# A change to a kernel

A Trainium2 kernel in Tile. Each change is traced through the code before it is run; then its result is given, and at the end why.

## The inputs

From the reference program:

~~~python
D_MODEL = 1024
BATCH = 1
SEQ = 256
DEPTH = 2
GRID_W = 64
CTX_LEN = 256
N_AB = (DEPTH + 1) // 2
N_C = DEPTH // 2
F32 = jnp.float32
EPS = 1e-6
HY_D = 768
HY_ORDER = 2
HY_EMB = 33
HY_BANDS = (HY_EMB - 1) // 2
HY_FILT = 64
HY_CONV = 3
HY_DECAY_SHORT = 0.3
HY_DECAY_LONG = 1.5
HY_TARGET = 1e-2
S5_D = 256
S5_GROUP = 16
S5_GROUPS = S5_D // S5_GROUP
S5_STATE = 64
S5_DT_MIN = 1e-3
S5_DT_MAX = 1e-1
C_HEADS = 8
C_HEAD_DIM = 128
C_D = C_HEADS * C_HEAD_DIM
C_CHUNK = 64
MOE_GROUPS = 4
MOE_EPG = 8
MOE_TOPK = 2
MOE_HIDDEN = 256
kernel_name = 'hyena_s5_hgrn2_hmoe_prefix_trunk'
~~~

## The kernel

This version passes the check below. Parts that the changes do not touch are left out, as marked.

~~~python
import math
from contextlib import ExitStack
import numpy as np
import concourse.bass as bass
import concourse.tile as tile
from concourse import mybir
from concourse._compat import with_exitstack
F32 = mybir.dt.float32
F32R = mybir.dt.float32r
I32 = mybir.dt.int32
U8 = mybir.dt.uint8
AF = mybir.ActivationFunctionType
ALU = mybir.AluOpType
AX = mybir.AxisListType
# ... lines 15 to 21 stand in the diff
T = 512
HY = 768
NG = HY // 256
EPS = 1e-6
MAGIC = 12582912.0
# ... lines 27 to 40 left out
def constants():
# ... lines 42 to 44 left out
    sel = np.zeros((P, 4, P), f32)
    for j in range(4):
        sel[32 * j, j, :] = 1.0
    f = np.arange(P)
    dft = np.zeros((P, 8, P), np.float64)
    for par in range(2):
        tt = 2 * np.arange(P) + par
        ang = np.pi * (2 * f[None, :] + 1) * tt[:, None] / 512.0
        dft[:, 0 + par, :] = np.cos(ang)
        dft[:, 2 + par, :] = np.sin(ang)
# ... lines 55 to 61 stand in the diff
    mk = [(sh[:, None] // (2 * h) == sh[None, :] // (2 * h)) & (sh[:, None] // h != sh[None, :] // h)
          for h in (1, 2, 4, 8, 16, 32, 64)]
    c['k_mask'] = np.ascontiguousarray(np.stack(mk, axis=1).astype(f32))
    L = 256
    pos = np.arange(L, dtype=f32)
    t = pos / f32(max(L - 1, 1))
    w = (f32(2.0 * math.pi) * pos / f32(L)).astype(f32)
    bands = np.linspace(1e-4, 15, 16, dtype=f32)
# ... lines 70 to 72 left out
    deltas = np.abs(np.linspace(math.log(1e-2) / 1.5, math.log(1e-2) / 0.3, HY, dtype=f32))
    win = np.exp(-t[:, None] * deltas).astype(f32)
    c['k_win'] = np.ascontiguousarray(np.stack([win[0::2], win[1::2]], axis=1))
    return c
class Env:
    def __init__(self, ctx, tc, a, out, dbg, stop):
        nc = tc.nc
        self.ctx, self.tc, self.nc, self.a, self.out = ctx, tc, nc, a, out
# ... lines 81 to 86 stand in the diff
        return self.tc.high_priority(n)
    def dump(self, name, ap):
        if self.dbg is not None:
            self.dbg(name, ap)
    def done(self, name):
        return self.stop == name
    def psum(self, stack, side=None, **tags):
        pool = stack.enter_context(self.tc.tile_pool(name="ps_" + "_".join(tags), bufs=1, side=side, space=PSUM, reuse_waits="tile"))
        for t, (n, bufs) in tags.items():
            self.pp[t] = (pool, n, bufs)
    def bank(self, tag):
        pool, n, bufs = self.pp[tag]
        return pool.tile([P, 512] if n == 1 else [P, n, 512], F32, tag=tag, name=f"{tag}_t", bufs=bufs)
    def mm(self, o, l, r, st, sp):
        self.TE.matmul(o, l, r, start=st, stop=sp)
    def tr(self, o, i):
        k = i.shape[0]
        self.TE.transpose(o, i, self.ident[:k, :k])
    def act(self, o, i, f, **k):
        self.S.activation(o, i, f, **k)
    def copy(self, o, i, e=None):
        (e or self.V).tensor_copy(o, i)
    def tt(self, o, x, y, op, e=None):
        (e or self.V).tensor_tensor(o, x, y, op=op)
    def stt(self, o, x, s, y, op0, op1):
        self.V.scalar_tensor_tensor(o, x, s, y, op0=op0, op1=op1)
    def ts(self, o, x, s1, op0, s2=None, op1=None, e=None):
        if op1 is None:
            (e or self.V).tensor_scalar(o, x, s1, None, op0=op0)
# ... lines 116 to 124 stand in the diff
    shape[axis] = n
    return v.to_broadcast(shape)
def split_w(E, w, k0, nk, e=None):
    hi = E.wsp.tile([P, KD, P], F32R, tag="whi", name="whi")
    lo = E.wsp.tile([P, KD, P], F32R, tag="wlo", name="wlo")
    sl = slice(k0, k0 + nk)
    with E.first():
        E.act(hi[:, sl], w, AF.Copy)
        E.tt(lo[:, sl], w, hi[:, sl].bitcast(F32), SUB, e)
    return hi, lo
def mm3(E, o, w, h, ks, n0=0, n=T):
    last = len(ks) - 1
    for i, k in enumerate(ks):
        E.mm(o, w[0][:, k, :], h[0][:, k, n0:n0 + n], i == 0, False)
        E.mm(o, w[0][:, k, :], h[1][:, k, n0:n0 + n], False, False)
        E.mm(o, w[1][:, k, :], h[0][:, k, n0:n0 + n], False, i == last)
def boot(E, bp, prepare):
    a, V, SY = E.a, E.V, E.SY
    pers = E.pers
    spec = [
        ('c', a['c'].rearrange("o (k p) -> (o k) p", p=P)),
        ('cc', a['c_ctx'].rearrange("(k p) -> k p", p=P)),
        ('n1', a['norm1_g'].rearrange("l (k p) -> (l k) p", p=P)),
        ('mb', a['mod_b'].rearrange("l (k p) -> (l k) p", p=P)),
        ('cw', a['hy_conv_w'].rearrange("o w (k p) -> (o w k) p", p=P)),
        ('cb', a['hy_conv_b'].rearrange("o (k p) -> (o k) p", p=P)),
# ... lines 151 to 157 stand in the diff
    groups, n = [[]], 0
    for nm, ap in spec:
        r = ap.shape[0]
        if n + r > P:
            groups.append([])
            n = 0
# ... lines 164 to 174 stand in the diff
    E.xT = pers.tile([P, KD, T], F32, name="xT")
    E.sc = pers.tile([P, KD, 32], F32, name="sc")
    V.memset(E.sc, 0.0)
    def rows(gi):
        rt = bp.tile([P, P], F32, name=f"rows{gi}")
        for nm, ap, r0, r in groups[gi]:
            SY.dma_start(rt[r0:r0 + r, :], ap)
            E.prm[nm] = pt[:, gi, r0:r0 + r]
        return rt[:r0 + r], gi
    def columns(rt, gi):
        n = rt.shape[0]
        b = E.bank("s5")
        E.tr(b[:, :n], rt)
        E.copy(pt[:, gi, :n], b[:, :n])
    E.mw = [E.wload(a['mod_w'][0][:, 0:512], "mw0_0")]
# ... lines 190 to 197 left out
    later = []
# ... lines 199 to 202 left out
    for k in range(KD):
        b = E.bank("s5")
        for j in range(4):
            E.tr(b[:, j * P:(j + 1) * P], x_sb[:, j, k * P:(k + 1) * P])
        if k % 2:
            E.copy(E.xT[:, k, :], b)
        else:
            E.act(E.xT[:, k, :], b, AF.Copy)
    def rest():
# ... lines 212 to 233 stand in the diff
    for _ in range(3):
        E.tt(t, r, r, MUL)
        E.stt(t, t, -0.5, v, MUL, MUL)
        E.stt(r, t, 1.5, r, ADD, MUL)
def rstd_tail(E, b, q4, count, pool, tag):
    rs = pool.tile([P, 128], F32, name="rs")
    v = pool.tile([P, 128], F32, name="rv")
    E.ts(v[:, :q4], b[:, :q4], 1.0 / count, MUL, EPS, ADD)
    rsqrt(E, rs[:, :q4], v[:, :q4], pool.tile([P, 128], F32, name="rt")[:, :q4])
    b2 = E.bank(tag)
# ... lines 244 to 271 stand in the diff
        nm = pool.tile([P, KD, T], F32, tag="x", name="nm")
        for k in range(KD):
            with E.first():
                E.tt(nm[:, k, :n], src[:, k, :n], rb[:, :n], MUL)
    def modulate(hh, g, mT):
        with E.first():
            A = pool.tile([P, 2, KD], F32, name="A")
            for r in range(2):
                E.stt(A[:, r, :], mT[:, r, 8:16], 1.0, g, ADD, MUL)
            for k in range(KD):
                t = nm[:, k]
                for r in range(n // TL):
                    sl = slice(r * TL, (r + 1) * TL)
# ... lines 285 to 288 left out
def reduce_angle(E, r, arg, kf, e_clamp=True):
# ... lines 290 to 294 left out
def filter_net(E, hdn2, fl):
    a, SY = E.a, E.SY
# ... lines 297 to 303 left out
    for i, nm in enumerate(('hy_fb1', 'hy_ff1', 'hy_fb2', 'hy_ff2')):
# ... lines 305 to 307 left out
    fp = fl.tile([64, 4], F32, name="fp")
# ... lines 309 to 322 left out
def cmul(E, o, x, y, t, e=None, conj=False):
# ... lines 324 to 332 left out
def exp_exact(E, out, x, pool, n):
    f = lambda nm: pool.tile([P, n], F32, name=nm)
    xc, kf, r, q = f("ex_x"), f("ex_k"), f("ex_r"), f("ex_q")
    E.ts(xc, x, 88.0, ALU.min, -87.0, ALU.max)
    E.ts(kf, xc, LOG2E, MUL, MAGIC, ADD)
    E.ts(kf, kf, MAGIC, SUB)
    E.stt(r, kf, -LN2_HI, xc, MUL, ADD)
    E.stt(r, kf, -LN2_LO, r, MUL, ADD)
    E.ts(q, r, 1.0 / 5040, MUL)
    for d in (720, 120, 24, 6, 2, 1):
        E.stt(q, q, 1.0 / d, r, ADD, MUL)
    E.ts(q, q, 1.0, ADD)
    E.ts(kf, kf, 127.0, ADD, 8388608.0, MUL)
    ki = pool.tile([P, n], I32, name="ex_i")
    E.copy(ki, kf)
    E.tt(out, q, ki.bitcast(F32), MUL)
# ... lines 349 to 362 left out
    for _ in range(2):
# ... lines 364 to 366 left out
def s5_tables(E, o, tp):
    a, V, SY, G = E.a, E.V, E.SY, E.G
# ... lines 369 to 374 left out
    with E.nc.allow_non_contiguous_dma(reason="32 values"):
# ... lines 376 to 402 left out
    den, q = t16("den"), t16("q")
# ... lines 404 to 413 left out
    for r, nm in enumerate(('s5_b_re', 's5_b_im')):
# ... lines 415 to 427 left out
    for r, nm in enumerate(('s5_c_re', 's5_c_im')):
# ... lines 429 to 447 left out
    for _ in range(3):
# ... lines 449 to 466 left out
def s5_quarter_tables(E, o, q, hp, tp):
    G = E.G
# ... lines 469 to 481 left out
    be = lambda v: [bcast(z, 2, 8) for z in v]
# ... lines 483 to 498 left out
    for g2 in range(2):
        b, b2 = E.bank("s5"), E.bank("s5")
# ... lines 501 to 513 left out
def s5_prepare(E, o, sp):
    SY, G = E.SY, E.G
# ... lines 516 to 529 left out
def s5_mixer(E, o, hT, ycat, w_u, sp, ws):
# ... lines 531 to 539 left out
    with E.pool("s5g", 1, "right") as gp:
# ... lines 541 to 549 left out
        for m in range(2):
            sg = gp.tile([P, 512], F32, name="sg")
# ... lines 552 to 576 left out
def s5_quarter(E, o, qi, U, ud, y, Gm, Hm, Km, wp):
    V = E.V
# ... lines 579 to 599 left out
    sc = wp.tile([P, 2, 4, 64], F32, tag="pq", name="sc")
# ... lines 601 to 610 left out
    for r in range(2):
        op = SUB if r else ADD
        E.tt(prev[0:64, r], tA[0:64, r, :, 0:64], tB[0:64, 1 - r, :, 0:64], op)
        for s in range(2):
            sl = slice(32 * s, 32 * s + 32)
# ... lines 616 to 639 left out
def hyena_spectra(E, u, hdn2, kp, tp):
    V, G = E.V, E.G
    fw3 = tp.tile([64, 2, 2, P], F32, tag="fw3", name="fw3")
    win = tp.tile([P, 2, P], F32, tag="win", name="win")
    sl = slice(u * P, (u + 1) * P)
# ... lines 645 to 657 left out
    sq = hw.rearrange("p o a d c -> p (o a d) c")
# ... lines 659 to 663 left out
    nv = kp.tile([P, 5, 2], F32, tag="nv", name="nv")
    n2, rn, t, bn, sc = (nv[:, i] for i in range(5))
# ... lines 666 to 681 left out
    v4 = lambda x: x.rearrange("p (c o n) -> p o c n", c=2, o=2)
# ... lines 683 to 718 left out
        E.act(y, b, AF.Identity, scale=cw[:, 18 + ct:19 + ct], bias=cb[:, ct:ct + 1])
# ... lines 720 to 723 left out
    for nm, w, c0 in (("v", wv, 12), ("x1", wx1, 0)):
# ... lines 725 to 737 left out
def hyena_unit(E, u, K, sc, zv, x1, ycat, wp):
# ... lines 739 to 749 left out
    for s in range(2):
        E.stt(yc[:, s], bv[:, s], sc, yc[:, s], MUL, MUL)
def layer0_mixer(E):
    class O:
        pass
    o = O()
# ... lines 756 to 762 stand in the diff
    with ExitStack() as l0:
        E.psum(l0, "left", **{"in": (1, 2), "tr": (1, 1)})
        pl = l0.enter_context(E.pool("p_l0", 1))
        ycat = pl.tile([P, KD, T], F32, name="ycat")
        hdn2 = pl.tile([64, 256], F32, name="hdn2")
        s5s = ExitStack()
        E.psum(s5s, "right", s5=(1, 5))
        p_h = l0.enter_context(E.pool("p_h", 1))
        hT = [p_h.tile([P, KD, T], F32R, tag=f"h{i}", name=f"h0_{i}") for i in range(2)]
        E.wsp = l0.enter_context(E.pool("wsp", 2))
# ... lines 773 to 788 left out
        E.s5h = 1
# ... lines 790 to 802 left out
        with hys, E.pool("hyzb", 2, "right") as zb, E.pool("hyk", 2, "right") as kp, E.pool("hyt", 1, "right") as tp, \
# ... lines 804 to 813 left out
            mods = iter([(0, q) for q in range(8, 12)] + [(1, q) for q in range(8)])
# ... lines 815 to 826 left out
            def out_proj(ks):
                for k in ks:
                    E.act(yh[0][:, k], ycat[:, k], AF.Copy)
                    E.tt(yh[1][:, k], ycat[:, k], yh[0][:, k].bitcast(F32), SUB, E.G)
                for i in range(8):
                    b = E.bank("in")
                    w = wo[i // 4][:, ks[0]:ks[-1] + 1, (i % 4) * P:(i % 4 + 1) * P]
                    mm3(E, b, split_w(E, w, ks[0], len(ks), E.G), yh, ks)
                    for r in range(2):
                        sl = slice(r * TL, (r + 1) * TL)
                        E.stt(E.xT[:, i, sl], b[:, sl], E.mT[0][:, r, 16 + i:17 + i], E.xT[:, i, sl], MUL, ADD)
            wo = [E.wload(E.a['ab_w_out'][0][:, q * 512:(q + 1) * 512], f"wo{q}") for q in range(2)]
            out_proj((4, 5, 6, 7))
            out_proj((0, 1))
# ... lines 841 to 914 stand in the diff
    wgt = a['moe_w_gate'][l].rearrange("g e (k p) n -> (g e) p k n", p=P)
    wup = a['moe_w_up'][l].rearrange("g e (k p) n -> (g e) p k n", p=P)
# ... lines 917 to 925 stand in the diff
            b = E.bank("ga")
            for kk in range(2):
                k = 2 * k2 + kk
                for j in range(nt):
                    for hi, src in enumerate((hh, hl)):
                        E.mm(b[:, kk * 256:(kk + 1) * 256], src[:, j, k * P:(k + 1) * P], OHm[:, j, :],
                             j == 0 and hi == 0, j == nt - 1 and hi == 1)
            E.act(Xe[:, 2 * k2:2 * k2 + 2].rearrange("p k s -> p (k s)"), b, AF.Copy)
        for pi in range(2):
# ... lines 935 to 941 stand in the diff
                w = E.wdr.tile([P, 2, D], F32, tag="wd", name="wd")
                SY.dma_start(w, wdn[ex])
                Wd.append(w)
            pg = E.bank("pg")
            for k in range(KD):
                for e in range(2):
                    E.mm(pg[64 * e:64 * e + 64, :], Xe[:, k, (2 * pi + e) * 64:(2 * pi + e) * 64 + 64], W[e][:, k, :],
                         k == 0, k == KD - 1)
            sg = mp.tile([P, 256], F32, tag="sg", name="sg", bufs=2)
# ... lines 951 to 956 left out
            ex = 4 * eb + 2 * pi
# ... lines 958 to 981 left out
            if len(batch) == 2:
                for k in range(KD):
                    b = E.bank("sc")
                    for i, (yh, yl, OT) in enumerate(batch):
                        E.mm(b[:, :n], yh[:, k * P:(k + 1) * P], OT[:, :n], i == 0, False)
                        E.mm(b[:, :n], yl[:, k * P:(k + 1) * P], OT[:, :n], False, i == 1)
                    for r in range(n // TL):
                        sl = slice(r * TL, (r + 1) * TL)
                        E.stt(E.xT[:, k, sl], b[:, sl], mT[:, r, 40 + k:41 + k], E.xT[:, k, sl], MUL, ADD)
                batch = []
# ... lines 992 to 1018 stand in the diff
        with E.pool("moe", 1) as mp, ExitStack() as pst:
            E.psum(pst, ga=(1, 2), pg=(1, 1), ht=(1, 1), py=(2, 1), sc=(1, 2))
            moe_experts(E, l, nt, mT, key, gate, hh, hl, mp)
            np_rv = E.nc.values_load(npass[0:1, 0:1], min_val=0, max_val=7)
            with E.tc.For_i(0, np_rv, 1):
                E.ts(key, key, 64.0, SUB)
                moe_experts(E, l, nt, mT, key, gate, hh, hl, mp)
NH = 2
# ... lines 1027 to 1038 stand in the diff
    sg = gp.tile([P, DS], F32, name="sgm")
    q = gp.tile([P, DS], F32, name="q")
    fcv = [FC[:, 0, 0:DS], FC[:, 1, 1:DS + 1]]
# ... lines 1042 to 1077 stand in the diff
    for i in range(2 * NH):
        E.mm(b[:, i * P:(i + 1) * P], X.rearrange("p h t -> p (h t)")[:, i * P:(i + 1) * P], q[:, i * P:(i + 1) * P], True, True)
    E.act(att[:, :, 0, :], b.rearrange("p (i t) -> p i t", t=P), AF.Copy)
    E.tt(QA, FL, bcast(qv, 1, 2), MUL)
    Pr = FL.rearrange("p d h t -> p d (h t)")
    for li in range(8):
        h = 1 << li
        nb = DS // h
        if li < 7:
            X = wp.tile([P, DS], F32, tag="X", name="X")
# ... lines 1088 to 1094 left out
        else:
            b = E.bank("at")
            for i in range(NH):
                E.mm(b[:, 2 * i * P:(2 * i + 1) * P], KL[:, 0, i, 0:P], QA[:, 1, i, P:TL], True, True)
                E.mm(b[:, (2 * i + 1) * P:(2 * i + 2) * P], KL[:, 1, i, P:TL], QA[:, 0, i, 0:P], True, True)
            E.act(att[:, :, 1, :], b.rearrange("p (i t) -> p i t", t=P), AF.Copy)
        qu = strided(QA, 0, [DS + h, 2], [2 * h, nb // 2], [1, h])
        E.tt(qu, qu, strided(Pr, 1, [nb - 1, 2], [2, nb // 2], [0, h]), MUL)
# ... lines 1103 to 1113 stand in the diff
            for d in range(2):
                E.mm(b[:, i * TL:(i + 1) * TL], KC[:, d, i * TL + x * P:i * TL + (x + 1) * P], QA[:, 1 - d, i, :], d == 0, d == 1)
        E.act(attc[:, x, :], b, AF.Copy)
    b = E.bank("at")
    for i in range(NH):
        for x in range(2):
            E.mm(b[:, i * TL:(i + 1) * TL], v[:, 2 + x, i * P:(i + 1) * P], attc[:, x, i * TL:(i + 1) * TL], x == 0, False)
        for c in range(2):
            vv = v[:, c, i * P:(i + 1) * P]
# ... lines 1123 to 1130 stand in the diff
    for j in range(4):
        E.mm(b[32 * j:32 * j + 32, :P], E.ones[:, :32], sq[:, j * P:(j + 1) * P], True, True)
    rb = rstd_tail(E, b, P, P, wp, "at")
    E.dump(f"o1_{G}", o)
# ... lines 1135 to 1141 stand in the diff
    E.dump('mT1', mT)
# ... lines 1143 to 1152 stand in the diff
            SY.dma_start(mf, a['k_mask'])
            E.copy(masks, mf)
        delta = pl.tile([P, DS], F32, name="delta")
        V.memset(delta, 0.0)
        V.memset(delta[:, 0:1], 1.0)
        V.memset(delta[:, TL:TL + 1], 1.0)
        lb = pl.tile([P, 2, 8], F32, name="lb")
        oml = pl.tile([P, 2, 8], F32, name="oml")
        with E.pool("lbp", 1) as lp:
            x4 = E.prm['lb'].rearrange("p (d l k) -> p l d k", d=2, l=2)
            mx = lp.tile([P, 2, 8], F32, name="mx")
            e2 = lp.tile([P, 2, 2, 8], F32, name="e2")
            d2 = lp.tile([P, 2, 2, 8], F32, name="d2")
            E.tt(mx, x4[:, 0], x4[:, 1], ALU.max)
            for r in range(2):
                E.tt(d2[:, r], x4[:, r], mx, SUB)
            exp_exact(E, e2.rearrange("p l d k -> p (l d k)"), d2.rearrange("p l d k -> p (l d k)"), lp, 32)
            E.tt(mx, e2[:, 0], e2[:, 1], ADD)
            V.reciprocal(mx, mx)
            E.tt(lb, e2[:, 1], mx, MUL)
# ... lines 1173 to 1241 stand in the diff
    nc = _bacc.Bacc("TRN2", target_bir_lowering=False, num_devices=1)
    arrays, aps = {}, {}
    given = {name: np.ascontiguousarray(inputs[name]) for name in _INS}
    given.update(constants())
    for name, arr in given.items():
        arrays[f"in_{name}_dram"] = arr
        aps[name] = nc.dram_tensor(f"in_{name}_dram", arr.shape, mybir.dt.from_np(arr.dtype), kind="ExternalInput").ap()
# ... lines 1249 to 1253 left out
~~~

## The check

Each version is built for the chip and then run in the instruction-level simulator with its race detector on. The run must end, and the outputs must be finite and agree with the reference within bounds. A version can fail by a data race, a semaphore race, a deadlock, NaN or inf, wrong values, a read of memory that it has not written, or a refusal by the build. The simulator fills memory that was never written with NaN and refuses most reads of bytes that still belong to an earlier tile. Tile gives a tile its slot at its first write; tiles of one tag take their slots in the order in which the code first writes them, while other ready work may be reordered; a deadlock over slots is found when the kernel is built.

## Change 1, to the kernel above

~~~diff
--- before.py
+++ after.py
@@ -15,7 +15,7 @@
 PSUM = bass.MemoryType.PSUM
 ADD, SUB, MUL = ALU.add, ALU.subtract, ALU.mult
 P = 128
-TCARGS = dict(schedule_with_timeline_sim=True)
+TCARGS = dict()
 D = 1024
 KD = D // P
 TL = 256
@@ -55,7 +55,7 @@
         dft[:, 4 + par, :] = np.cos(ang).T / 256.0
         dft[:, 6 + par, :] = np.sin(ang).T / 256.0
     strict = (np.arange(P)[:, None] < np.arange(P)[None, :]).astype(f32)
-    iota = np.broadcast_to(np.arange(64, dtype=f32), (P, 64))
+    iota = np.broadcast_to(np.concatenate([np.arange(1, 65), np.arange(8, 0, -1)]).astype(f32), (P, 72))
     c['k_sq'] = np.concatenate([ident, sel.reshape(P, 512), strict, iota], axis=1)
     c['k_dft'] = dft.astype(f32)
     sh = np.arange(P)
@@ -81,6 +81,7 @@
         self.V, self.S, self.G, self.TE, self.SY = nc.vector, nc.scalar, nc.gpsimd, nc.tensor, nc.sync
         self.dbg, self.stop = dbg, stop
         self.pp = {}
+        self.sqp = None
     def pool(self, name, bufs=1, side=None):
         return self.tc.tile_pool(name=name, bufs=bufs, side=side, reuse_waits="tile")
     def first(self, n=None):
@@ -116,9 +117,11 @@
         else:
             (e or self.V).tensor_scalar(o, x, s1, s2, op0=op0, op1=op1)
     def wload(self, src, name):
-        t = self.ring.tile([P, KD, 512], F32, tag="wgu", name=name)
+        t = self.wtile(name)
         self.SY.dma_start(t, src.rearrange("(k p) n -> p k n", p=P))
         return t
+    def wtile(self, name, slot=None):
+        return (slot or self.ring).tile([P, KD, 512], F32, tag="wgu", name=name)
 def bcast(ap, axis, n):
     v = ap.unsqueeze(axis)
     shape = list(v.shape)
@@ -151,7 +154,6 @@
         ('hb', a['hy_bias'].rearrange("o r (k p) -> (o r k) p", p=P)),
         ('glb', a['s5_glu_b'].rearrange("o (k p) -> (o k) p", p=P)),
         ('n2', a['norm2_g'].rearrange("l (k p) -> (l k) p", p=P)),
-        ('fg', a['final_g'].rearrange("(k p) -> k p", p=P)),
         ('cg', a['c_norm_g'].rearrange("o (k p) -> (o k) p", p=P)),
         ('lb', a['c_lower_bounds'].rearrange("d l (k p) -> (d l k) p", p=P)),
     ]
@@ -164,11 +166,12 @@
         groups[-1].append((nm, ap, n, r))
         n += r
     pt = pers.tile([P, len(groups), P], F32, name="pt")
-    ksq = pers.tile([P, 832], F32, name="ksq")
+    ksq = pers.tile([P, 840], F32, name="ksq")
     E.ident = ksq[:, 0:128]
     E.sel = ksq[:, 128:640].rearrange("p (j m) -> p j m", j=4)
     E.strict = ksq[:, 640:768]
     E.iota = ksq[:, 768:832]
+    E.rev = ksq[:, 832:840]
     E.ones = pers.tile([P, P], F32, name="ones")
     V.memset(E.ones, 1.0)
     E.prm = {}
@@ -212,22 +215,26 @@
         for x in later:
             columns(*x)
     return rest
-def mod_tile(E, l, q, w=None):
+def mod_tile(E, l, q, w=None, tr="tr", later=False):
     if w is None:
         w = E.wload(E.a['mod_w'][l][:, q * 512:(q + 1) * 512], f"mw{l}_{q}")
     b = E.bank("in")
     for k in range(KD):
         j = k % 4
         E.mm(b[32 * j:32 * j + 32, :], E.sc[:, k, :], w[:, k, :], k < 4, k >= 4)
-    ms = E.mod.tile([P, 512], F32, name="ms")
+    ms = E.mod.tile([P, 512], F32, name="ms", bufs=2)
     E.act(ms, b, AF.Copy)
-    b2 = E.bank("tr")
-    for s in range(4):
-        E.tr(b2[:, s * P:(s + 1) * P], ms[:, s * P:(s + 1) * P])
-    m4 = E.mod.tile([P, 2, 4], F32, name="m4")
-    E.V.tensor_reduce(m4, b2.rearrange("p (s j q) -> p q s j", s=4, j=4)[:, 0:2], axis=AX.X, op=ADD)
-    mb = E.prm['mb'][:, l * 48 + 4 * q:l * 48 + 4 * q + 4]
-    E.tt(E.mT[l][:, :, 4 * q:4 * q + 4], m4, bcast(mb, 1, 2), ADD)
+    def columns():
+        b2 = E.bank(tr)
+        for s in range(4):
+            E.tr(b2[:, s * P:(s + 1) * P], ms[:, s * P:(s + 1) * P])
+        m4 = E.mod.tile([P, 2, 4], F32, name="m4")
+        E.V.tensor_reduce(m4, b2.rearrange("p (s j q) -> p q s j", s=4, j=4)[:, 0:2], axis=AX.X, op=ADD)
+        mb = E.prm['mb'][:, l * 48 + 4 * q:l * 48 + 4 * q + 4]
+        E.tt(E.mT[l][:, :, 4 * q:4 * q + 4], m4, bcast(mb, 1, 2), ADD)
+    if later:
+        return columns
+    columns()
 def rsqrt(E, r, v, t):
     E.ts(r.bitcast(I32), v.bitcast(I32), 1, ALU.logical_shift_right)
     E.ts(r.bitcast(I32), r.bitcast(I32), -1.0, MUL, 1597463007.0, ADD)
@@ -244,28 +251,41 @@
     for j in range(4):
         E.mm(b2[:, j * q4:(j + 1) * q4], E.sel[:, j, :], rs[:, :q4], True, True)
     return b2
-def rstd(E, src, n, pool, tag):
+def rstd(E, src, n, pool, tag, mid=None):
     q4 = n // 4
     b = E.bank(tag)
     for k in range(KD):
-        sq = pool.tile([P, 512], F32, name="sq", bufs=2)
+        sq = (E.sqp or pool).tile([P, 512], F32, tag="ms", name="sq", bufs=2)
         E.act(sq[:, :n], src[:, k, :n], AF.Square)
         for j in range(4):
             E.mm(b[32 * j:32 * j + 32, :q4], E.ones[:, :32], sq[:, j * q4:(j + 1) * q4], k == 0, k == KD - 1)
-    return rstd_tail(E, b, q4, D, pool, tag)
-def norm_mod(E, dst, src, g, mT, i_shift, i_scale, n, tag):
+    later = mid() if mid else ()
+    b = rstd_tail(E, b, q4, D, pool, tag)
+    for f in later:
+        f()
+    return b
+def norm_mod(E, dst, src, g, mT, i_shift, i_scale, n, tag, mid=None):
+    two = isinstance(dst, list)
     with E.pool("norm", 2) as E.norm:
         A = E.norm.tile([P, 2, KD], F32, name="A")
         for r in range(2):
             E.stt(A[:, r, :], mT[:, r, i_scale * 8:i_scale * 8 + 8], 1.0, g, ADD, MUL)
-        rb = rstd(E, src, n, E.norm, tag)
+        rb = rstd(E, src, n, E.norm, tag, mid)
         for k in range(KD):
             tmp = E.norm.tile([P, 512], F32, name="nm")
             E.tt(tmp[:, :n], src[:, k, :n], rb[:, :n], MUL)
             for r in range(n // TL):
                 sl = slice(r * TL, (r + 1) * TL)
-                E.act(dst[:, k, sl], tmp[:, sl], AF.Identity, scale=A[:, r, k:k + 1],
-                      bias=mT[:, r, i_shift * 8 + k:i_shift * 8 + k + 1])
+                sc, sh = A[:, r, k:k + 1], mT[:, r, i_shift * 8 + k:i_shift * 8 + k + 1]
+                if two:
+                    E.act(dst[0][:, k, sl], tmp[:, sl], AF.Identity, scale=sc, bias=sh)
+                    E.ts(tmp[:, sl], tmp[:, sl], sc, MUL, sh, ADD)
+                elif (k + r) % 2:
+                    E.ts(dst[:, k, sl], tmp[:, sl], sc, MUL, sh, ADD, E.G)
+                else:
+                    E.act(dst[:, k, sl], tmp[:, sl], AF.Identity, scale=sc, bias=sh)
+            if two:
+                E.tt(dst[1][:, k, :n], tmp[:, :n], dst[0][:, k, :n].bitcast(F32), SUB, E.G if k % 2 else E.V)
 def norm_split(E, src, n, tag, pool):
     with E.pool("norm", 1) as norm:
         rb = rstd(E, src, n, norm, tag)
@@ -756,7 +776,7 @@
     w_in = E.a['ab_w_in'][0].rearrange("(k p) n -> p k n", p=P)
     X1, X2, VV, UU = 0, HY, 2 * HY, 3 * HY
     def pair(c0, c1, name):
-        t = E.ring.tile([P, KD, 512], F32, tag="wgu", name=name)
+        t = E.wtile(name)
         for i, c in enumerate((c0, c1)):
             E.SY.dma_start(t[:, :, i * 256:(i + 1) * 256], w_in[:, :, c:c + 256])
         return t[:, :, 0:256], t[:, :, 256:512]
@@ -841,74 +861,103 @@
             out_proj((2, 3))
     E.dump('ycat', ycat)
     E.dump('x1', E.xT)
-def first_max(E, oh, mx, vals, iota, tmp, idx):
-    w = vals.shape[-1]
+def first_max(E, oh, mx, vals, tmp, idx):
+    n = vals.shape[1]
+    rev = bcast(E.rev, 1, n)
     E.V.tensor_reduce(mx, vals, axis=AX.X, op=ALU.max)
-    E.tt(tmp, vals, bcast(mx, 2, w), ALU.is_equal)
-    E.ts(tmp, tmp, -64.0, MUL, 64.0, ADD)
-    E.tt(tmp, tmp, iota, ADD)
-    E.V.tensor_reduce(idx, tmp, axis=AX.X, op=ALU.min)
-    E.tt(oh, iota, bcast(idx, 2, w), ALU.is_equal)
-def moe_route(E, l, hT, nt, key, gate, npass, rp):
+    E.tt(tmp, vals, bcast(mx, 2, 8), ALU.is_equal)
+    E.tt(tmp, tmp, rev, MUL)
+    E.V.tensor_reduce(idx, tmp, axis=AX.X, op=ALU.max)
+    E.tt(oh, rev, bcast(idx, 2, 8), ALU.is_equal)
+def moe_route(E, l, hT, hh, hl, nt, key, gate, npass, rp, fill):
     V, SY, a = E.V, E.SY, E.a
-    f = lambda nm, *sh: rp.tile([P, nt, *sh], F32, name=nm)
-    wge = rp.tile([P, KD, 36], F32, name="wge")
-    bge = rp.tile([P, 36], F32, name="bge")
-    SY.dma_start(wge[:, :, 0:4], a['moe_wg'][l].rearrange("(k p) n -> p k n", p=P))
-    SY.dma_start(wge[:, :, 4:36], a['moe_we'][l].rearrange("(k p) n -> p k n", p=P))
-    SY.dma_start(bge[:, 0:4], a['moe_bg'][l].partition_broadcast(P))
-    SY.dma_start(bge[:, 4:36], a['moe_be'][l].partition_broadcast(P))
+    R = nt * 5
+    n = nt * P
+    wge = rp.tile([P, KD, 64], F32, name="wge")
+    bge = rp.tile([P, 40], F32, name="bge")
+    SY.dma_start(wge[:, :, 0:32], a['moe_we'][l].rearrange("(k p) n -> p k n", p=P))
+    SY.dma_start(wge[:, :, 32:36], a['moe_wg'][l].rearrange("(k p) n -> p k n", p=P))
+    SY.dma_start(bge[:, 0:32], a['moe_be'][l].partition_broadcast(P))
+    SY.dma_start(bge[:, 32:36], a['moe_bg'][l].partition_broadcast(P))
+    V.memset(wge[:, :, 36:64], 0.0)
+    V.memset(bge[:, 36:40], -3.0e38)
+    ones = rp.tile([P, P], F32R, name="ones_r")
+    strict = rp.tile([P, P], F32R, name="strict_r")
+    sel = rp.tile([P, nt + 1, 32], F32R, name="sel")
+    lg = rp.tile([P, R, 8], F32, name="lg")
+    E.copy(ones, E.ones)
+    E.copy(strict, E.strict)
+    E.ts(sel[:, nt], E.ones[:, 0:32], 0.0, MUL)
+    lgj = lg.rearrange("p (j g) e -> p j (g e)", j=nt)
+    def tokens(kh, j):
+        b = E.bank("pd")
+        for k in range(4):
+            E.tr(b[:, k * P:(k + 1) * P], hT[:, 4 * kh + k, j * P:(j + 1) * P])
+        sl = slice(kh * 512, (kh + 1) * 512)
+        E.act(hh[:, j, sl], b, AF.Copy)
+        E.tt(hl[:, j, sl], b, hh[:, j, sl].bitcast(F32), SUB)
     b = E.bank("r")
+    for k in range(KD):
+        h = 64 * (k % 2)
+        E.mm(b[h:h + 64, :n], wge[:, k, :], hT[:, k, :], k < 2, k >= KD - 2)
+        if k >= 4 and k - 4 < nt:
+            tokens(0, k - 4)
+    with E.first():
+        lT = rp.tile([P, n], F32, name="lT")
+        E.act(lT, b[:, :n], AF.Copy)
+        b = E.bank("r")
+        for j in range(nt):
+            E.tr(b[:, j * P:(j + 1) * P], lT[:, j * P:(j + 1) * P])
     for j in range(nt):
-        for k in range(KD):
-            E.mm(b[:, j * 36:(j + 1) * 36], hT[:, k, j * P:(j + 1) * P], wge[:, k, :], k == 0, k == KD - 1)
-    lg = f("lg", 36)
-    E.tt(lg, b[:, :nt * 36].rearrange("p (j n) -> p j n", n=36), bcast(bge, 1, nt), ADD)
-    i4, i8 = bcast(E.iota[:, 0:4], 1, nt), bcast(E.iota[:, 0:8], 1, nt)
-    gl = lg[:, :, 0:4]
-    gmx, gid, t4, ohg = f("gmx"), f("gid"), f("t4", 4), f("ohg", 4)
-    first_max(E, ohg, gmx, gl, i4, t4, gid)
-    el = f("el", 4, 8)
-    E.tt(el, lg[:, :, 4:36].rearrange("p j (g e) -> p j g e", g=4), bcast(ohg, 3, 8), MUL)
-    ein = f("ein", 8)
-    V.tensor_reduce(ein, el.rearrange("p j g e -> p j e g"), axis=AX.X, op=ADD)
-    m1, m2, id1, t8, oh1, oh2, e2 = f("m1"), f("m2"), f("id1"), f("t8", 8), f("oh1", 8), f("oh2", 8), f("e2", 8)
-    first_max(E, oh1, m1, ein, i8, t8, id1)
-    E.stt(e2, oh1, -3.0e38, ein, MUL, ADD)
-    first_max(E, oh2, m2, e2, i8, t8, id1)
-    sel = f("sel", 4, 8)
-    E.tt(t8, oh1, oh2, ADD)
-    E.tt(sel, bcast(ohg, 3, 8), bcast(t8, 2, 4), MUL)
-    sv = sel.rearrange("p j g e -> p j (g e)")
-    b = E.bank("r")
-    for j in range(nt):
-        for i in range(j + 1):
-            E.mm(b[:, j * 32:(j + 1) * 32], E.ones if i < j else E.strict, sv[:, i], i == 0, i == j)
-    for i in range(nt):
-        E.mm(b[:, nt * 32:nt * 32 + 32], E.ones, sv[:, i], i == 0, i == nt - 1)
-    E.stt(key, b[:, :nt * 32].rearrange("p (j n) -> p j n", n=32), 1.0, sv, ADD, MUL)
-    E.ts(key, key, 1.0, SUB)
+        tokens(1, j)
+    later = fill()
+    with E.first():
+        V.tensor_reduce(lgj, b[:, :n].rearrange("p (j h e) -> p j e h", h=2, j=nt)[:, :, 0:40], axis=AX.X, op=ADD)
+        E.tt(lgj, lgj, bcast(bge, 1, nt), ADD)
+        rt = lambda nm, *sh: rp.tile([P, R, *sh], F32, name=nm)
+        m1, m2, id_, oh1, oh2, t8, e2 = rt("m1"), rt("m2"), rt("id"), rt("oh1", 8), rt("oh2", 8), rt("t8", 8), rt("e2", 8)
+        first_max(E, oh1, m1, lg, t8, id_)
+        E.stt(e2, oh1, -3.0e38, lg, MUL, ADD)
+        first_max(E, oh2, m2, e2, t8, id_)
+        E.tt(t8, oh1, oh2, ADD)
+        v4 = lambda x: x.rearrange("p (j g) e -> p j g e", j=nt)
+        ohg = v4(oh1)[:, :, 4, 0:4]
+        sv = sel[:, :nt].rearrange("p j (g e) -> p j g e", g=4)
+        for j in range(nt):
+            E.tt(sv[:, j], v4(t8)[:, j, 0:4], bcast(ohg[:, j], 2, 8), MUL)
+        c = E.bank("r")[:, :(nt + 1) * 32]
+        E.mm(c, strict, sel.rearrange("p j n -> p (j n)"), True, False)
+        cv = c.rearrange("p (j n) -> p j n", n=32)
+        for i in range(nt):
+            E.mm(cv[:, i + 1:], ones, bcast(sel[:, i], 1, nt - i), False, i == nt - 1)
+        E.stt(key, cv[:, :nt], 1.0, sel[:, :nt].bitcast(F32), ADD, MUL)
+    for f in later:
+        f()
     cm = rp.tile([P, 8], F32, name="cm")
-    V.tensor_reduce(cm[:, 0:1], b[:, nt * 32:nt * 32 + 32], axis=AX.X, op=ALU.max)
-    E.ts(cm[:, 1:8], E.iota[:, 1:8], 64.0, MUL)
+    V.tensor_reduce(cm[:, 0:1], cv[:, nt], axis=AX.X, op=ALU.max)
+    E.ts(cm[:, 1:8], E.iota[:, 0:7], 64.0, MUL)
     E.tt(cm[:, 1:8], cm[:, 1:8], cm[:, 0:1].to_broadcast([P, 7]), ALU.is_lt)
     V.tensor_reduce(cm[:, 0:1], cm[:, 1:8], axis=AX.X, op=ADD)
     E.copy(npass, cm[:, 0:1])
-    dx = rp.tile([P, nt, 5], F32, name="dx")
-    ex = rp.tile([P, nt, 5], F32, name="ex")
-    E.tt(dx[:, :, 0:4], gl, bcast(gmx, 2, 4), SUB)
-    E.tt(dx[:, :, 4], m2, m1, SUB)
-    exp_exact(E, ex.rearrange("p j n -> p (j n)"), dx.rearrange("p j n -> p (j n)"), rp, nt * 5)
-    den, w1 = f("den"), f("w1")
+    dx = rp.tile([P, nt, 8], F32, name="dx")
+    ex = rp.tile([P, nt, 8], F32, name="ex")
+    mj = lambda m: m.rearrange("p (j g) -> p j g", j=nt)
+    E.tt(dx[:, :, 0:4], lgj[:, :, 32:36], bcast(mj(m1)[:, :, 4], 2, 4), SUB)
+    E.tt(dx[:, :, 4:8], mj(m2)[:, :, 0:4], mj(m1)[:, :, 0:4], SUB)
+    exp_exact(E, ex.rearrange("p j n -> p (j n)"), dx.rearrange("p j n -> p (j n)"), rp, nt * 8)
+    den = rp.tile([P, nt], F32, name="den")
+    w1 = rp.tile([P, nt, 2, 4], F32, name="w1")
     V.tensor_reduce(den, ex[:, :, 0:4], axis=AX.X, op=ADD)
-    E.ts(w1, ex[:, :, 4], 1.0, ADD)
-    E.tt(den, den, w1, MUL)
-    V.reciprocal(w1, den)
-    E.tt(oh1, oh1, bcast(w1, 2, 8), MUL)
-    E.tt(w1, w1, ex[:, :, 4], MUL)
-    E.tt(oh2, oh2, bcast(w1, 2, 8), MUL)
-    E.tt(t8, oh1, oh2, ADD)
-    E.tt(gate, bcast(ohg, 3, 8), bcast(t8, 2, 4), MUL)
+    E.ts(w1[:, :, 0], ex[:, :, 4:8], 1.0, ADD)
+    E.tt(w1[:, :, 0], w1[:, :, 0], bcast(den, 2, 4), MUL)
+    V.reciprocal(w1[:, :, 1], w1[:, :, 0])
+    E.tt(w1[:, :, 0], w1[:, :, 1], ohg, MUL)
+    E.tt(w1[:, :, 1], w1[:, :, 0], ex[:, :, 4:8], MUL)
+    for j in range(nt):
+        gj = gate[:, j]
+        E.tt(gj, v4(oh1)[:, j, 0:4], bcast(w1[:, j, 0], 2, 8), MUL)
+        E.tt(v4(t8)[:, j, 0:4], v4(oh2)[:, j, 0:4], bcast(w1[:, j, 1], 2, 8), MUL)
+        E.tt(gj, gj, v4(t8)[:, j, 0:4], ADD)
 def moe_experts(E, l, nt, mT, key, gate, hh, hl, mp):
     V, S, SY, a = E.V, E.S, E.SY, E.a
     n = nt * P
@@ -917,9 +966,10 @@
     wdn = a['moe_w_down'][l].rearrange("g e (k p) n -> (g e) p k n", p=P)
     batch = []
     for eb in range(8):
-        OH = mp.tile([P, nt, 4, 64], F32R, tag="OH", name="OH", bufs=2)
-        for j in range(nt):
-            E.tt(OH[:, j], bcast(key[:, j, 4 * eb:4 * eb + 4], 2, 64), bcast(E.iota, 1, 4), ALU.is_equal)
+        OH = E.ohp.tile([P, nt, 4, 64], F32R, tag="OH", name="OH", bufs=2)
+        with E.first() if eb == 0 else ExitStack():
+            for j in range(nt):
+                E.tt(OH[:, j], bcast(key[:, j, 4 * eb:4 * eb + 4], 2, 64), bcast(E.iota, 1, 4), ALU.is_equal)
         OHm = OH.rearrange("p j e s -> p j (e s)")
         Xe = mp.tile([P, KD, 256], F32, tag="Xe", name="Xe", bufs=2)
         for k2 in range(KD // 2):
@@ -935,7 +985,7 @@
             W, Wd = [], []
             for e in range(2):
                 ex = 4 * eb + 2 * pi + e
-                w = E.ring.tile([P, KD, 512], F32, tag="wgu", name="wgu")
+                w = E.wtile("wgu")
                 SY.dma_start(w[:, :, 0:256], wgt[ex])
                 SY.dma_start(w[:, :, 256:512], wup[ex])
                 W.append(w)
@@ -992,27 +1042,22 @@
 def moe(E, l, mT, n):
     nt = n // P
     with E.pool("wdr", 3, "right") as E.wdr, E.pool("moer", 1) as rp:
+        E.ohp = rp
         hh = rp.tile([P, nt, D], F32R, name="hh")
         hl = rp.tile([P, nt, D], F32R, name="hl")
         key = rp.tile([P, nt, 32], F32, name="key")
         gate = rp.tile([P, nt, 4, 8], F32, name="gate")
         npass = rp.tile([P, 1], I32, name="npass")
         with E.pool("moeh", 1) as hp, ExitStack() as pst:
-            E.psum(pst, **{"r": (1, 4), "pd": (2, 1), "in": (1, 1), "tr": (1, 1)})
-            if l == 0:
-                for q in range(8, 12):
-                    mod_tile(E, 1, q)
+            E.psum(pst, **{"r": (1, 2), "n": (1, 2), "pd": (1, 2), "in": (1, 2)})
             hT = hp.tile([P, KD, n], F32, name="hTm")
-            norm_mod(E, hT, E.xT, E.prm['n2'][:, 8 * l:8 * l + 8], mT, 3, 4, n, "r")
-            E.dump(f'h{l}m', hT)
-            moe_route(E, l, hT, nt, key, gate, npass, hp)
-            for j in range(nt):
-                b = E.bank("pd")
-                for k in range(KD):
-                    E.tr(b[:, k // 4, (k % 4) * P:(k % 4 + 1) * P], hT[:, k, j * P:(j + 1) * P])
-                bf = b.rearrange("p a c -> p (a c)")
-                E.act(hh[:, j], bf, AF.Copy)
-                E.tt(hl[:, j], bf, hh[:, j].bitcast(F32), SUB)
+            mods = iter(range(8, 12) if l == 0 else ())
+            def fill():
+                return [mod_tile(E, 1, q, tr="pd", later=True) for _, q in zip(range(2), mods)]
+            with E.tc.manual_schedule(engines={E.TE.engine}):
+                norm_mod(E, hT, E.xT, E.prm['n2'][:, 8 * l:8 * l + 8], mT, 3, 4, n, "n", fill)
+                E.dump(f'h{l}m', hT)
+                moe_route(E, l, hT, hh, hl, nt, key, gate, npass, hp, fill)
         gate = gate.rearrange("p j g e -> p j (g e)")
         E.dump(f'moe{l}gate', gate)
         E.dump(f'key{l}', key)
@@ -1027,12 +1072,21 @@
 DS = NH * TL
 def strided(ap, off, *dims):
     return bass.AP(ap.tensor, ap.offset + off, [list(ap.ap[0])] + [list(d) for d in dims])
-def hgrn_group(E, G, hT, wz, wi, wq, wg, lb, oml, masks, delta, yo, gp, wp):
+def split_pair(E, w, e=None):
+    pool = E.split.pop(0)
+    E.split.append(pool)
+    t = pool.tile([P, 2, KD, NH * P], F32R, tag="wgu", name="whl")[:, :, :w.shape[1]]
+    with E.first():
+        E.act(t[:, 0], w, AF.Copy)
+        E.tt(t[:, 1], w, t[:, 0].bitcast(F32), SUB, e)
+    return t[:, 0], t[:, 1]
+def hgrn_group(E, G, hT, weights, lb, oml, masks, delta, yo, gp, wp):
     V, S = E.V, E.S
     heads = range(NH * G, NH * G + NH)
     FL = gp.tile([P, 2, NH, TL], F32, name="FL")
     KL = gp.tile([P, 2, NH, TL], F32, name="KL")
-    FC = gp.tile([P, 2, DS + 2], F32, name="FC")
+    big = lambda nm: gp.tile([P, 2, DS + 2], F32, tag="big", name=nm, bufs=4)
+    FC = big("FC")
     KC = gp.tile([P, 2, DS], F32, name="KC")
     QA = gp.tile([P, 2, NH, TL], F32, name="QA")
     v = gp.tile([P, 4, NH * P], F32, name="v")
@@ -1042,36 +1096,40 @@
     V.memset(FC[:, 0, DS:DS + 1], 0.0)
     V.memset(FC[:, 1, 0:1], 0.0)
     for d in range(2):
+        wz = weights(G, 3 + d, E.V if G == 0 else E.G)
         for i, hd in enumerate(heads):
             b = E.bank("in")
-            for k in range(KD):
-                E.mm(b, wz[:, k, d * NH * P + i * P:d * NH * P + (i + 1) * P], hT[:, k, :], k == 0, k == KD - 1)
-            z = wp.tile([P, T], F32, name="z")
-            E.act(z, b, AF.Sigmoid)
+            mm3(E, b, [x[:, :, i * P:(i + 1) * P] for x in wz], hT, range(KD))
+            z = E.xT[:, 4 * d + 2 * i:4 * d + 2 * i + 2, TL:]
+            E.act(z, b.rearrange("p (s t) -> p s t", s=2), AF.Sigmoid)
             a0, a1 = oml[:, d, hd:hd + 1], lb[:, d, hd:hd + 1]
-            E.ts(FL[:, 1 - d, i], z[:, :TL], a0, MUL, a1, ADD)
-            E.ts(fcv[d][:, i * TL:(i + 1) * TL], z[:, TL:], a0, MUL, a1, ADD)
+            E.ts(FL[:, 1 - d, i], z[:, 0], a0, MUL, a1, ADD)
+            E.ts(fcv[d][:, i * TL:(i + 1) * TL], z[:, 1], a0, MUL, a1, ADD)
         E.ts(KL[:, d], FL[:, 1 - d], -1.0, MUL, 1.0, ADD)
         E.ts(KC[:, d], fcv[d], -1.0, MUL, 1.0, ADD)
     V.memset(FC[:, 0, TL:TL + 1], 0.0)
     V.memset(FC[:, 1, TL:TL + 1], 0.0)
+    wi = weights(G, 2, E.G)
     for j in range(4):
-        b = E.bank("in")
+        b = E.bank("in")[:, :NH * P]
+        h = [x[:, :, j * P:(j + 1) * P] for x in hT]
         for k in range(KD):
-            E.mm(b[:, :NH * P], hT[:, k, j * P:(j + 1) * P], wi[:, k, :], k == 0, k == KD - 1)
-        E.act(v[:, j, :], b[:, :NH * P], AF.Copy)
-    for w, o, fn in ((wq, q, AF.Silu), (wg, sg, AF.Sigmoid)):
+            E.mm(b, h[0][:, k], wi[0][:, k, :], k == 0, False)
+            E.mm(b, h[0][:, k], wi[1][:, k, :], False, False)
+            E.mm(b, h[1][:, k], wi[0][:, k, :], False, k == KD - 1)
+        E.act(v[:, j, :], b, AF.Copy)
+    for nm, o, fn in ((0, q, AF.Silu), (1, sg, AF.Sigmoid)):
+        wx = weights(G, nm, E.G)
         b = E.bank("in")
         for i in range(NH):
-            for k in range(KD):
-                E.mm(b[:, i * TL:(i + 1) * TL], w[:, k, i * P:(i + 1) * P], hT[:, k, :TL], k == 0, k == KD - 1)
+            mm3(E, b[:, i * TL:(i + 1) * TL], [x[:, :, i * P:(i + 1) * P] for x in wx], hT, range(KD), 0, TL)
         E.act(o, b, fn)
     qv = q.rearrange("p (h t) -> p h t", h=NH)
-    ex = wp.tile([P, 2, DS], F32, name="ex")
+    ex = big("ex")[:, :, :DS]
     V.tensor_tensor_scan(ex[:, 0, ::-1], FC[:, 0, 1:DS + 1][:, ::-1], delta, 0.0, op0=MUL, op1=ADD)
     V.tensor_tensor_scan(ex[:, 1], FC[:, 1, 0:DS], delta, 0.0, op0=MUL, op1=ADD)
     E.tt(KC, KC, ex, MUL)
-    att = gp.tile([P, 2 * NH, 2, P], F32, name="att")
+    att = big("att").rearrange("p a n -> p (a n)")[:, :2 * DS].rearrange("p (i w t) -> p i w t", i=2 * NH, w=2)
     X = wp.tile([P, NH, TL], F32, tag="X", name="X")
     E.tt(X, KL[:, 0], KL[:, 1], ADD)
     b = E.bank("at")
@@ -1103,11 +1161,14 @@
         if li < 7:
             ku = strided(KL, 0, [DS + h, 2], [2 * h, nb // 2], [1, h])
             E.tt(ku, ku, strided(Pr, nb + 1, [-nb - 1, 2], [2, nb // 2], [0, h]), MUL)
-            Pn = wp.tile([P, 2, nb // 2], F32, tag=f"Pr{li % 2}", name="Pr")
+            if li % 2:
+                Pn = FL.rearrange("p d h t -> p (d h t)")[:, :nb].rearrange("p (d b) -> p d b", d=2)
+            else:
+                Pn = wp.tile([P, 2, nb // 2], F32, tag="Pr", name="Pr")
             pv = Pr.rearrange("p d (b two) -> p d b two", two=2)
             E.tt(Pn, pv[:, :, :, 0], pv[:, :, :, 1], MUL)
             Pr = Pn
-    attc = gp.tile([P, 2, DS], F32, name="attc")
+    attc = big("attc")[:, :, :DS]
     for x in range(2):
         b = E.bank("at")
         for i in range(NH):
@@ -1123,8 +1184,8 @@
             for w in range(2):
                 t0 = i * TL + (c if w == 0 else 1 - c) * P
                 E.mm(b[:, t0:t0 + P], vv, att[:, 2 * i + c, w, :], False, c == 1 and w == 1)
-    o = wp.tile([P, DS], F32, name="o")
-    sq = wp.tile([P, DS], F32, name="osq")
+    o = FL[:, 1].rearrange("p h t -> p (h t)")
+    sq = wp.tile([P, DS], F32, tag="X", name="osq")
     E.act(o, b, AF.Copy)
     E.act(sq, b, AF.Square)
     b = E.bank("at")
@@ -1135,7 +1196,11 @@
     for i, hd in enumerate(heads):
         sl = slice(i * TL, (i + 1) * TL)
         E.stt(o[:, sl], o[:, sl], E.prm['cg'][:, hd:hd + 1], rb[:, sl], MUL, MUL)
-    E.tt(yo[:, NH * G:NH * G + NH].rearrange("p h t -> p (h t)"), o, sg, MUL)
+    E.tt(o, o, sg, MUL)
+    sl = slice(NH * G, NH * G + NH)
+    E.act(yo[0][:, sl].rearrange("p h t -> p (h t)"), o, AF.Copy)
+    ov = o.rearrange("p (h t) -> p h t", h=NH)
+    E.tt(yo[1][:, sl], ov, yo[0][:, sl].bitcast(F32), SUB)
 def layer1_mixer(E):
     a, V, SY = E.a, E.V, E.SY
     mT = E.mT[1]
@@ -1143,10 +1208,10 @@
     with ExitStack() as l1:
         E.psum(l1, **{"in": (1, 3), "at": (1, 5)})
         pl = l1.enter_context(E.pool("p_l1", 1))
-        hT = pl.tile([P, KD, T], F32, name="hT1")
-        yo = pl.tile([P, 8, TL], F32, name="yo")
+        hT = [pl.tile([P, KD, T], F32R, tag=f"h{i}", name=f"h1_{i}") for i in range(2)]
+        yo = [pl.tile([P, KD, TL], F32R, name=f"yo{i}") for i in range(2)]
+        E.split = [E.ring, l1.enter_context(E.pool("whl", 1))]
         norm_mod(E, hT, E.xT, E.prm['n1'][:, 8:16], mT, 0, 1, T, "at")
-        E.dump('h1', hT)
         masks = pl.tile([P, 7, P], U8, name="masks")
         with E.pool("mkp", 1) as mkp:
             mf = mkp.tile([P, 7, P], F32, name="mf")
@@ -1173,69 +1238,96 @@
             E.ts(oml, lb, -1.0, MUL, 1.0, ADD)
         w_in = a['c_w_in'][0].rearrange("(k p) n -> p k n", p=P)
         W = NH * P
-        def pair(c0, c1, name):
-            t = E.ring.tile([P, KD, 512], F32, tag="wgu", name=name)
-            for i, c in enumerate((c0, c1)):
-                SY.dma_start(t[:, :, i * W:(i + 1) * W], w_in[:, :, c:c + W])
-            return t
+        raws = iter([(G, r) for G in range(8 // NH) for r in ((3 * D, 4 * D), (2 * D, 0), (D,))])
+        blocks = {}
+        def load():
+            for G, cols in [x for _, x in zip(range(1), raws)]:
+                t = E.wtile("wraw")
+                for i, c in enumerate(cols):
+                    sl = slice(i * W, (i + 1) * W)
+                    SY.dma_start(t[:, :, sl], w_in[:, :, c + G * W:c + (G + 1) * W])
+                    blocks[G, c // D] = t[:, :, sl]
+        def weights(G, c, e):
+            w = split_pair(E, blocks[G, c], e)
+            if c in (4, 0, 1):
+                load()
+            return w
+        def out_proj(ks):
+            n = len(ks)
+            for m2 in range(4):
+                w = split_pair(E, wo[m2 // 2][:, ks[0]:ks[-1] + 1, (m2 % 2) * W:(m2 % 2 + 1) * W], E.G)
+                b = E.bank("in")
+                for i in range(2):
+                    mm3(E, b[:, i * TL:(i + 1) * TL], [x[:, :, i * P:(i + 1) * P] for x in w],
+                        [y[:, ks[0]:ks[-1] + 1] for y in yo], range(n), 0, TL)
+                for i in range(2):
+                    m = 2 * m2 + i
+                    E.stt(E.xT[:, m, :TL], b[:, i * TL:(i + 1) * TL], mT[:, 0, 16 + m:17 + m], E.xT[:, m, :TL], MUL, ADD)
+        load()
+        load()
         with E.pool("hgg", 2) as gp, E.pool("hgw", 1) as wp:
             for G in range(8 // NH):
-                c = G * W
-                wz = pair(3 * D + c, 4 * D + c, "wz")
-                wiq = pair(2 * D + c, c, "wiq")
-                if G % 2 == 0:
-                    wg = E.ring.tile([P, KD, 512], F32, tag="wgu", name="wg")
-                    SY.dma_start(wg, w_in[:, :, D + c:D + c + 512])
-                hgrn_group(E, G, hT, wz, wiq[:, :, :W], wiq[:, :, W:], wg[:, :, (G % 2) * W:(G % 2 + 1) * W], lb, oml,
-                           masks, delta, yo, gp, wp)
-        E.dump('yo1', yo)
-        for qh in range(2):
-            w = E.wload(a['c_w_out'][0][:, qh * 512:(qh + 1) * 512], f"cwo{qh}")
-            for m2 in range(2):
-                b = E.bank("in")
-                for mm_ in range(2):
-                    m = 2 * m2 + mm_
-                    for k in range(KD):
-                        E.mm(b[:, mm_ * TL:(mm_ + 1) * TL], w[:, k, m * P:(m + 1) * P], yo[:, k, :], k == 0, k == KD - 1)
-                for mm_ in range(2):
-                    i = qh * 4 + 2 * m2 + mm_
-                    E.stt(E.xT[:, i, :TL], b[:, mm_ * TL:(mm_ + 1) * TL], mT[:, 0, 16 + i:17 + i], E.xT[:, i, :TL], MUL, ADD)
+                hgrn_group(E, G, hT, weights, lb, oml, masks, delta, yo, gp, wp)
+            wo = []
+            for i in range(2):
+                wo.append(pl.tile([P, KD, 512], F32, tag=f"h{i}", name=f"cwo{i}"))
+                SY.dma_start(wo[i], a['c_w_out'][0][:, i * 512:(i + 1) * 512].rearrange("(k p) n -> p k n", p=P))
+            out_proj(range(0, 6))
+            out_proj(range(6, 8))
     E.dump('x3', E.xT[:, :, :TL])
-def finish(E):
-    with E.pool("fin", 2) as fp, ExitStack() as pst:
-        E.psum(pst, r=(1, 2), pd=(2, 2))
-        rb = rstd(E, E.xT, TL, fp, "r")
-        y = fp.tile([P, KD, TL], F32, name="yf", bufs=1)
-        for k in range(KD):
-            E.stt(y[:, k, :], E.xT[:, k, :TL], E.prm['fg'][:, k:k + 1], rb[:, :TL], MUL, MUL)
+def finish(E, gt):
+    with E.pool("fin", 1) as fp, ExitStack() as pst:
+        E.psum(pst, pd=(2, 2))
+        ss = fp.tile([P, 4, 2], F32, name="ss")
+        bs = []
         for j in range(2):
-            o = fp.tile([P, D], F32, name="of")
             b = E.bank("pd")
+            bs.append(b)
             for k in range(KD):
-                E.tr(b[:, k // 4, (k % 4) * P:(k % 4 + 1) * P], y[:, k, j * P:(j + 1) * P])
-            E.act(o[:, 0:512], b[:, 0], AF.Copy)
-            E.copy(o[:, 512:1024], b[:, 1])
-            E.SY.dma_start(E.out[j * P:(j + 1) * P, :], o)
+                E.tr(b[:, k // 4, (k % 4) * P:(k % 4 + 1) * P], E.xT[:, k, j * P:(j + 1) * P])
+            sq = fp.tile([P, D], F32, tag="sq", name="sqf", bufs=2)
+            E.act(sq, b.rearrange("p a c -> p (a c)"), AF.Square, accum_out=ss[:, 0, j:j + 1])
+        E.ts(ss[:, 1], ss[:, 0], 1.0 / D, MUL, EPS, ADD)
+        rsqrt(E, ss[:, 2], ss[:, 1], ss[:, 3])
+        for j in range(2):
+            for h in range(2):
+                o = fp.tile([P, 512], F32, name="of", bufs=4)
+                r = ss[:, 2, j:j + 1]
+                sl = slice(h * 512, (h + 1) * 512)
+                if j == 0 and h == 1:
+                    E.act(o, bs[j][:, h], AF.Copy, scale=r)
+                    E.tt(o, o, gt[:, sl], MUL, E.G)
+                else:
+                    E.stt(o, bs[j][:, h], r, gt[:, sl], MUL, MUL)
+                E.SY.dma_start(E.out[j * P:(j + 1) * P, sl], o)
 @with_exitstack
 def kernel_body(ctx: ExitStack, tc: tile.TileContext, a, out, dbg=None, stop=None):
     E = Env(ctx, tc, a, out, dbg, stop)
     E.pers = ctx.enter_context(E.pool("pers", 1))
     E.ring = ctx.enter_context(E.pool("ring", 3))
-    E.mod = ctx.enter_context(E.pool("mod", 1))
     E.mT = [E.pers.tile([P, 2, 48], F32, name=f"mT{l}") for l in range(2)]
-    layer0_mixer(E)
-    if E.stop is not None and E.stop in ('mod', 'filt', 's5', 'hyena', 'mix0'):
-        return
-    moe(E, 0, E.mT[0], T)
-    E.dump('x2', E.xT)
-    if E.done('moe0'):
-        return
+    with tc.block(schedule_with_timeline_sim=True):
+        mods = ExitStack()
+        E.mod = mods.enter_context(E.pool("mod", 1))
+        layer0_mixer(E)
+        if E.stop is not None and E.stop in ('mod', 'filt', 's5', 'hyena', 'mix0'):
+            return
+        E.sqp = E.mod
+        moe(E, 0, E.mT[0], T)
+        E.sqp = None
+        mods.close()
+        E.dump('x2', E.xT)
+        if E.done('moe0'):
+            return
     layer1_mixer(E)
     if E.done('mix1'):
         return
-    moe(E, 1, E.mT[1], TL)
-    E.dump('x4', E.xT[:, :, :TL])
-    finish(E)
+    with E.pool("fing", 1) as fg:
+        gt = fg.tile([P, D], F32, name="gt")
+        E.SY.dma_start(gt, a['final_g'].partition_broadcast(P))
+        moe(E, 1, E.mT[1], TL)
+        E.dump('x4', E.xT[:, :, :TL])
+        finish(E, gt)
 def kernel(**inputs):
     import concourse.bacc as _bacc
     from concourse.bass_utils import run_bass_kernel_spmd as _run
~~~

### Trace

1. Hunks in order.
 - `TCARGS` loses its scheduling flag; `iota` becomes 1..64 plus a reversed 8..1; `k_sq` widens; `E.sqp` and `wtile` appear; `fg` leaves the parameter rows; `ksq` becomes 840 wide.
 - `mod_tile` gains `tr` and a deferred `columns`, and `ms` gets 2 buffers. `rstd` takes `mid` and the tag `ms`. `norm_mod` may write a pair.
 - `first_max` and `moe_route` are rewritten; `OH` moves to `rp`; the moe PSUM tags become r, n, pd, in, two each.
 - `split_pair` alternates `E.ring` and `whl`; `hgrn_group` uses tag `big`, scratch in `xT`, and `FL` reused for `Pn` and `o`.
 - `layer1_mixer` streams weights, splits `yo`, and puts `wo` on tags h0 and h1. `finish` is rewritten. `tc.block` wraps layer 0.

2. Constants. Widths are 128 + 512 + 128 + 72 = 840, which equals the tile. `E.rev` is columns 832 to 839, holding 8..1. Key is now (rank + 1)·sel, so 1 upward when selected and 0 otherwise. `OH` compares with 1..64, so 0 matches nothing; after `SUB 64`, 65 becomes 1 and 0 becomes -64. `npass` uses `E.iota[:, 0:7]`, that is 1..7 times 64, as intended. Whether left-out lines read `E.iota` is not shown.

3. Does `first_max` still choose the first maximum? `is_equal` times rev, then max, gives 8 for lane 0 and 7 for lane 1, so the earliest tie wins; comparing rev with it gives a one-hot. Group row 4 has four lanes at 0 + -3.0e38, and `e2` adds -3.0e38 only to the winner, a real logit. No lane reaches inf.

4. Route layout, nt = 4, R = 20. `wge` columns 0:32, 32:36 and 36:64 are all written, and `bge` through 40. Matmuls for even k go to partitions 0:64, odd k to 64:128; `k < 2` starts each half and `k >= 6` stops it. The halves are different quadrants, and the Trainium skill's PSUM page clears bits by bank and quadrant, so one start does not disturb the other. `lT` is transposed per j, and the reduce over h adds both halves into 40 columns. For nt = 2, `k - 4 < nt` limits tokens to j = 0, 1.

5. Counts. The strict matmul covers 160 columns of one bank with start. Then `cv[:, i + 1:]` receives ones·sel[i], repeated nt - i times: i = 0 covers blocks 1..4, i = 3 covers only block 4. Block 4 of `sel` is zeroed by `E.ts(sel[:, nt], ...)`, so it ends as the total. The one start precedes all adds. Operands are 0 and 1, exact in F32R.

6. Gate. `w1[:, :, 0]` goes through (1 + e)·den, its reciprocal, then times `ohg`; `w1[:, :, 1]` is that times e. All slices are [P, 4], broadcast to [P, 4, 8] per j. Each is written before its read.

7. Could in-order PE in `manual_schedule` block on slots? Trip: `n` bank 1 for sums; mod 8 and 9 take both `in` banks; their `ms` copies need the two `ms` slots, held by the last `sq` tiles, whose readers are earlier matmuls. Then `rstd_tail` uses `n` bank 2, columns take two `pd` banks, tokens reuse them after ACT and V reads. Second fill: `ms` 3 and 4 wait on transposes already issued. The third `r` bank waits for the `lT` copy. Every wait points backwards. `zip(range(2), mods)` stops on the range first, so 10 and 11 are not lost. For l = 1 the iterator is empty.

8. Ring in layer 1, three slots. Tiles: raw34, raw20, s3; raw1 waits for the s3 and s4 splits of raw34, s4 being in `whl`. s2 takes s3's slot after its matmuls; raw34 of G = 1 takes raw20's after the split for 0. Five splits per group flip parity: in G = 1, s3 is in `whl`, s4 takes s1's slot. Each release comes from earlier code. Loads total 2 + 12 calls for 12 entries; surplus calls do nothing. Key (G, 1) is loaded after weight 4, (G + 1, 3) after weight 0, (G + 1, 2) after weight 1: all before use.

9. Does `z` in `xT[:, 4d + 2i : +2, TL:]` destroy live data? Reads of that half end in `norm_mod`; later code uses `:TL`: out_proj, `moe(E, 1, mT, TL)` and finish. Tile orders the write after the norm reads. Shape [P, 2, 256] matches the bank view.

10. `FL` reuse. li = 0 reads all of FL as `Pr`, writing Pn to tag `Pr`. li = 1 has nb = 256 and writes FL flat 0:256; li = 2 reads it and writes a new `Pr` tile, whose predecessor was last read at li = 1. li = 3 writes FL 0:64 from `Pr`; li = 6 ends in `Pr`, read at li = 7. The slice is contiguous, so `strided`'s step nb holds. `o` is FL 512:1024, last read at li = 0. `osq` shares `X`, finished by then.

11. `big`: FC, ex, att and attc are four tiles for four slots. att needs 1024 of 1028 columns and every column used is written.

12. Space in layer 1, in bytes. Persistent: xT 16384, sc 1024, pt 3 groups 1536, ksq 3360, ones 512, mT 768 = 23584. Ring 49152. p_l1: 32768 + 16384 + 896 + 2048 + 128 = 52224. whl 16384. gp: 32768 + 8192 + 8192 + 4·4128 = 65664. wp: 2048 + 2048 + 1536 = 5632. The sum is 212640 against about 208 KiB. It fits by about 200 on what is printed; left-out lines 1088 to 1094 could hold a tile. Closing `mods` before layer 1 is what keeps it under.

13. Out projection. `wo` shares h0/h1, so its DMA waits for the last hT matmuls. out_proj 0:6 and 6:8 partition the contraction, each adding gated sums into `xT`. Widths 256 per m2 give m = 0..7.

14. Finish. Square reads two adjacent banks with `accum_out`; `ss[:, 1]` is formed from both columns. ACT Copy with pointer scale takes a legal affine operand; G multiplies SBUF only, as the PSUM page requires. `gt` is loaded before use.

15. Weighing: all values, orders and slots close. The riskiest access is the scratch in `xT`, closed by `moe(E, 1, E.mT[1], TL)`. The remaining doubt is the margin of about 200 bytes and unseen lines. The forecast is a pass.

Verdict before the run: it passes the check (chance of passing: 77 in 100).

### Result

The version passed the check.

## Why change 1 passed

A near version deadlocked:

~~~text
DeadlockException: Deadlock detected!
Tile mw0_9_2156 (needed by I-2157, InstDMACopy from kernel.py::121) is waiting for a slot of tag 'w1' of pool 'ring' (bufs=1); all of that tag's slots are held by wx2_1779.
Tile yh0_3294 (needed by I-3304, InstActivation from kernel.py::107) is waiting for a slot of tag 'h0' of pool 'p_h' (bufs=1); all of that tag's slots are held by h0_0_81.
Tile whi_2390 (needed by I-2392, InstActivation from kernel.py::107) is waiting for a slot of tag 'whi' (without tag= or offset=, a tile's tag is its name) of pool 'wsp' (bufs=2); all of that tag's slots are held by whi_2310, whi_2351.
[cut]
~~~

From that version to this one (the hunks that bear on the fault; 7 others are left out):

~~~diff
--- before.py
+++ after.py
@@ -122,8 +122,5 @@
         return t
     def wtile(self, name, slot=None):
-        if slot is None:
-            slot = self.slots[self.turn % len(self.slots)]
-            self.turn += 1
-        return slot[0].tile([P, KD, 512], F32, tag=slot[1], name=name)
+        return (slot or self.ring).tile([P, KD, 512], F32, tag="wgu", name=name)
 def bcast(ap, axis, n):
     v = ap.unsqueeze(axis)
@@ -1303,6 +1305,5 @@
     E = Env(ctx, tc, a, out, dbg, stop)
     E.pers = ctx.enter_context(E.pool("pers", 1))
-    ring = ctx.enter_context(E.pool("ring", 1))
-    E.slots, E.turn = [(ring, f"w{i}") for i in range(3)], 0
+    E.ring = ctx.enter_context(E.pool("ring", 3))
     E.mT = [E.pers.tile([P, 2, 48], F32, name=f"mT{l}") for l in range(2)]
     with tc.block(schedule_with_timeline_sim=True):
~~~

The easiest place to break was the shared weight ring. Here every ring tile, through `wtile` and through `split_pair`, takes `tag="wgu"` from `E.pool("ring", 3)`. Two rules stated under the check keep it sound: a tile takes its slot at its first write, and tiles of one tag are first written in code order. So any of the three buffers that frees can serve the next tile, and a later ring tile cannot pass an earlier one.

The near version made three tags, `w0` to `w2`, with one buffer each, and `self.turn` bound each tile that `wtile` was given no slot for to one of them. The message reads: mw0_9_2156 waits for tag 'w1' (bufs=1), held by wx2_1779. These are layer 0 tiles, so the layer 1 rewrite is not where it stuck. A tile bound to `w1` cannot use another buffer, and the code-order rule no longer spans the ring.

So mw0_9 could go on only when wx2 was released. By their numbers, the `whi` and `yh0` tiles that wait come after mw0_9 in the code; whether they are part of the ring of waits or only stuck behind it cannot be read from the printed lines. The message is cut, so the closing edge is not shown. The kernel before the change already used one tag with 3 buffers, and `wtile` keeps that.

On a chip. No chip run of this version is shown, and a pass in the simulator leaves that open.

The trace in hindsight. The forecast was right. Step 8 decided most: it walked the three slots through layer 1, with 2 + 12 calls for 12 entries, and that walk recounts correctly. It never walked the ring in layer 0, where the near version stuck on mw0_9 and wx2, so the reason that matters was reached only in part. Step 12's sum of 212640 bytes recounts, but it could not see lines 1088 to 1094; the pass settles that the build found room. Step 2's doubt about unseen readers of `E.iota` is settled for this run too.

To carry over. When a helper that hands out ring buffers is changed, check whether all its tiles still share one tag with several buffers, or are bound to single-buffer tags, and walk every layer that calls it, not only the one rewritten.
